# Block with a bidirectional S5 scan, gated mixing heads and routed experts

A Trainium2 kernel in Tile, and a series of changes to it. Each change is traced through the code, then its result is given.

The kernel normalizes and modulates the tokens, then runs six gated mixing heads on the PE array while a Python generator issues the S5 branch piece by piece between head units. `pull` advances that generator a few yields at a time and stops early at a yield of "pause", so the generator's yields fix where S5 instructions fall in the code order kept under `tc.manual_schedule()`. The S5 branch works in four blocks `q`: `lift_b`, `lift_c`, `turn_b`, `phasors` and `toeplitz` prepare a block, `drive` forms the recurrence's input on the PE and VectorE, `scan` runs the recurrence on VectorE, and `read` forms its output on the PE. PSUM is split into four "mm", two "tr" and two "ac" banks, and SBUF tiles share slots by tag, with the S5 tiles made with `q=q` alternating between two pools by the parity of `q`. A later phase projects, normalizes, routes tokens to sixteen experts and combines their outputs.

## The inputs

The reference program's inputs, by name, type and shape:

~~~text
x: float32 [1, 1024, 1024]
c: float32 [1, 1024]
ctx: float32 [1, 256, 1024]
c_ctx: float32 [1024]
w_ada: float32 [1, 1024, 6144]
b_ada: float32 [1, 6144]
w_in: float32 [1, 1024, 1792]
gm_ws: float32 [1, 6, 128, 128]
gm_bs: float32 [1, 6, 128]
s5_a_re: float32 [1, 2, 16, 64]
s5_a_im: float32 [1, 2, 16, 64]
s5_log_step: float32 [1, 2, 16]
s5_b_re: float32 [1, 2, 16, 64, 16]
s5_b_im: float32 [1, 2, 16, 64, 16]
s5_c_re: float32 [1, 2, 16, 16, 64]
s5_c_im: float32 [1, 2, 16, 16, 64]
s5_d: float32 [1, 16, 16]
s5_w_glu: float32 [1, 256, 256]
s5_b_glu: float32 [1, 256]
w_out: float32 [1, 1024, 1024]
ln1_g: float32 [1, 1024]
ln1_b: float32 [1, 1024]
w_router: float32 [1, 1024, 16]
moe_w_gate: float32 [1, 16, 1024, 2816]
moe_w_up: float32 [1, 16, 1024, 2816]
moe_w_down: float32 [1, 16, 2816, 1024]
ln2_g: float32 [1, 1024]
ln2_b: float32 [1, 1024]
~~~

## The kernel

This version passes the check below. Parts that the changes do not touch are left out, as marked.

~~~python
import math
from contextlib import ExitStack
import concourse.bass as bass
import concourse.tile as tile
from concourse import mybir
from concourse._compat import with_exitstack
F32 = mybir.dt.float32
F32R = mybir.dt.float32r
BF = mybir.dt.bfloat16
I32 = mybir.dt.int32
AF = mybir.ActivationFunctionType
OP = mybir.AluOpType
PSUM = bass.MemoryType.PSUM
D = 1024
SEQ = 1024
NT = SEQ // 128
E = 16
DFF = 2816
ALPHA = 2.0 ** 0.25
LN_EPS = 1e-6
MAGIC = 12582912.0
PI = math.pi
PPE = 33
PULL0 = 12
PULL1 = 2
PULL2 = 4
AHEAD = 4
SMALL = [("ident", 128), ("combo", 130), ("before", 128), ("cc", 16), ("b_ada", 48), ("gm_bs", 6), ("b_glu", 2),
         ("w_router", 128), ("dcol", 8), ("id2", 16), ("tidx", 8), ("pidx", 1), ("slots", 128)]
def bc(ap, shape):
    return ap.to_broadcast(shape)
class S5:
    def __init__(self, nc, pool, psum, psum_tr, ident, id2, dcol):
        self.nc, self.ps, self.ptr = nc, psum, psum_tr
        self.ident, self.id2, self.dcol = ident, id2, dcol
        self.half = [pool, pool]
    def more(self, pool):
        self.half[1] = pool
    def t(self, name, *shape, tag=None, q=0):
        return self.half[q % 2].tile([128, *shape], F32, name=name, tag=tag or name)
# ... lines 41 to 54 left out
    def cmul(self, o, a, b, t):
        v = self.nc.vector
        v.tensor_tensor(t[0], a[0], b[0], OP.mult)
        v.tensor_tensor(t[1], a[1], b[1], OP.mult)
        v.tensor_tensor(t[2], a[0], b[1], OP.mult)
        v.tensor_tensor(t[3], a[1], b[0], OP.mult)
        v.tensor_tensor(o[0], t[0], t[1], OP.subtract)
        v.tensor_tensor(o[1], t[2], t[3], OP.add)
    def powers(self, out, base, n, t, sq):
# ... lines 64 to 68 left out
        k, i, cur = 2, 0, base
        while k < n:
            nxt = (sq[0][:, :, i:i + 1], sq[1][:, :, i:i + 1])
            self.cmul(nxt, cur, cur, [x[:, :, 0:1] for x in t])
            m = min(k, n - k)
            self.cmul([o[:, :, k:k + m] for o in out], [o[:, :, 0:m] for o in out],
                      [bc(x, [128, 16, m]) for x in nxt], [x[:, :, 0:m] for x in t])
            cur, k, i = nxt, k + m, i + 1
            yield
        return cur
    def flip(self, out, src, n, order):
        for c in range(2):
            o = out[c].rearrange("p (q d r) k -> p q d r k", q=4, d=2)
            s = src[c].rearrange("p (q d r) k -> p q d r k", q=4, d=2)
            for d in range(2):
                x = s[:, :, d, :, 0:n]
                self.nc.vector.tensor_copy(o[:, :, d], x if order[d] > 0 else x[:, :, :, ::-1])
    def load(self, src):
        self.par = self.t("par", 4, 160, tag="z0").rearrange("p a b -> p (a b)")
        self.nc.sync.dma_start(self.par[:, 0:560], src[:, 0:560])
    def load_c(self, src):
        self.pc = self.t("pc", 512)
        self.nc.sync.dma_start(self.pc, src[:, 560:1072])
    def params(self):
        nc, v = self.nc, self.nc.vector
        par = self.par
        scr = self.t("scr", 16, 160, tag="U").rearrange("p a b -> p (a b)")
        w = scr[:, 0:384].rearrange("p (a b) -> p a b", b=16)
# ... lines 97 to 141 left out
        v.tensor_tensor(y, lm, ai, OP.mult)
        v.tensor_tensor(x, x, y, OP.subtract)
        v.tensor_tensor(fi, x, inv, OP.mult)
        yield
        self.bb = (self.t("bbr", 16, 16), self.t("bbi", 16, 16))
        self.bz = (self.t("bzr", 16, 32), self.t("bzi", 16, 32))
        self.cmul(self.bb, (bc(fr[:, :, None], [128, 16, 16]), bc(fi[:, :, None], [128, 16, 16])), (br, bi), t4)
        for i in range(2):
            v.memset(self.bz[i], 0.0)
            for gp in range(2):
                rows = slice(64 * gp, 64 * gp + 64)
                v.tensor_scalar(self.bz[i][rows, :, 16 * gp:16 * gp + 16], self.bb[i][rows], -1.0 if i else 1.0, None,
                                op0=OP.mult)
        yield
# ... lines 156 to 158 left out
        v.tensor_tensor(self.r8, x, x, OP.mult)
        yield from self.powers(pw, [x[:, :, None] for x in lam], 9, t4, sq)
        self.pa = [self.t(f"pa{i}", 16, 9) for i in range(2)]
        self.pb = [self.t(f"pb{i}", 16, 8) for i in range(2)]
# ... lines 163 to 178 left out
        yield
        w8 = yield from self.powers(pw, ph, 16, t4, sq)
        self.eb = [self.t(f"eb{i}", 16, 16) for i in range(2)]
        self.flip(self.eb, pw, 16, (1, -1))
# ... lines 183 to 186 left out
        for c in range(2):
            v.tensor_copy(b16[c], w16[c])
        yield from self.powers(pw, b16, 10, t4, sq)
        self.ea = [self.t(f"ea{i}", 16, 10) for i in range(2)]
        self.flip(self.ea, pw, 10, (1, -1))
    def tmps(self, *shape):
        n = 1
        for s in shape:
            n *= s
        r = []
        for i in range(2):
            x = self.t(f"tmp{i}", 640, tag=f"tmp{i}")[:, 0:n]
            if len(shape) == 3:
                x = x.rearrange("p (a b c) -> p a b c", a=shape[0], b=shape[1])
            elif len(shape) == 2:
                x = x.rearrange("p (a b) -> p a b", a=shape[0])
            r.append(x)
        return r
    def cmul2(self, o, a, b, t, conj=False):
        v = self.nc.vector
        v.tensor_tensor(t[0], a[0], b[0], OP.mult)
        v.tensor_tensor(t[1], a[1], b[1], OP.mult)
        yield
        v.tensor_tensor(o[0], t[0], t[1], OP.add if conj else OP.subtract)
        v.tensor_tensor(t[0], a[0], b[1], OP.mult)
        yield
        v.tensor_tensor(t[1], a[1], b[0], OP.mult)
        v.tensor_tensor(o[1], t[0], t[1], OP.subtract if conj else OP.add)
        yield
    def lift_b(self, q):
        c = slice(4 * q, 4 * q + 4)
        sh = [128, 4, 8, 16]
        self.bl = [self.t(f"bl{i}", 4, 8, 16, tag=f"bp{i}", q=q) for i in range(2)]
        yield from self.cmul2(self.bl, [bc(x[:, c, :, None], sh) for x in self.pb],
                              [bc(x[:, c, None, :], sh) for x in self.bb], self.tmps(4, 8, 16))
    def turn_b(self):
        self.blT = [self.t(f"blT{i}", 4, 128) for i in range(2)]
        for i in range(2):
            ps = self.ptr()
            for k in range(4):
                self.nc.tensor.transpose(ps[:, k * 128:(k + 1) * 128], self.bl[i][:, k].rearrange("p j h -> p (j h)"),
                                         self.ident)
            self.nc.scalar.activation(self.blT[i].rearrange("p c x -> p (c x)"), ps, AF.Copy)
    def lift_c(self, q):
        c = slice(4 * q, 4 * q + 4)
        sh = [128, 4, 9, 16]
        cri = [self.pc[:, 256 * i:256 * i + 256].rearrange("p (c h) -> p c h", h=16) for i in range(2)]
        self.cx = [self.t(f"cx{i}", 4, 9, 16, q=q) for i in range(2)]
        yield from self.cmul2(self.cx, [bc(x[:, c, :, None], sh) for x in self.pa],
                              [bc(x[:, c, None, :], sh) for x in cri], self.tmps(4, 9, 16))
    def phasors(self, q):
        c = slice(4 * q, 4 * q + 4)
        sh = [128, 4, 10, 16]
        e = [self.t(f"e{i}", 4, 160) for i in range(2)]
        yield from self.cmul2([x.rearrange("p c (a b) -> p c a b", a=10) for x in e],
                   [bc(x[:, c, :, None], sh) for x in self.ea], [bc(x[:, c, None, :], sh) for x in self.eb],
                   self.tmps(4, 10, 16))
        self.e = e
    def toeplitz(self, q, dma, tz):
        nc, v = self.nc, self.nc.vector
        t0 = self.t("t0", 2, 16, 16)[0:32]
        ps = self.ptr()
        for d in range(2):
            for r in range(2):
                cc = d * 2 + r
                for i in range(2):
                    nc.tensor.matmul(ps[0:32, cc * 128:(cc + 1) * 128], self.bz[i][:, 4 * q + cc, :],
                                     self.cx[i][:, cc, d:d + 8, :].rearrange("p b h -> p (b h)"),
                                     start=(i == 0), stop=(i == 1))
        x = ps.rearrange("p (d r b h) -> p d r b h", d=2, r=2, b=8)[0:32]
        nc.scalar.activation(t0[:, :, 7:15, :], x[:, 0], AF.Copy)
        nc.scalar.activation(t0[:, :, 0:7, :], x[:, 1, :, 0:7], AF.Copy)
        nc.scalar.activation(t0[:, :, 15, :], x[:, 1, :, 7], AF.Copy)
        yield "pause"
        v.tensor_tensor(t0[:, :, 7], t0[:, :, 7], t0[:, :, 15], OP.add)
        for r in range(2):
            v.scalar_tensor_tensor(t0[:, r, 7, :], self.id2[0:32], self.dcol[0:32, 2 * q + r:2 * q + r + 1],
                                   t0[:, r, 7, :], op0=OP.mult, op1=OP.add)
        yield "pause"
        dma(tz[q], t0.rearrange("p r b h -> p (r b h)"))
        yield "pause"
        yield "pause"
        self.T = self.t("T", 2, 2, 128, q=q)
        for gp in range(2):
            o = tz[q, 16 * gp:16 * gp + 16]
            dma(self.T[:, :, gp], bass.AP(tensor=o.tensor, offset=o.offset, ap=[[16, 8], [512, 16], [256, 2], [1, 128]]))
    def drive(self, q, u, mm):
        nc, v = self.nc, self.nc.vector
        self.z = [self.t(f"z{i}", 4, 160) for i in range(2)]
        ps = []
        for d in range(2):
            for i in range(2):
                p = (self.ptr if d else mm)()
                ps.append(p[:, 0:320].rearrange("p (r n) -> p r n", r=2))
                for r in range(2):
                    for gp in range(2):
                        rows = slice(gp * 64, gp * 64 + 64)
                        g = 4 * q + 2 * r + gp
                        w = self.blT[i][:, d * 2 + r, rows]
                        if d == 0:
                            nc.tensor.matmul(p[rows, r * 160:r * 160 + 160], w, u[:, g, :], start=True, stop=True)
                        else:
                            nc.tensor.matmul(p[rows, r * 160:r * 160 + 128], w, u[:, g, 32:160], start=True,
                                             stop=True)
                            nc.tensor.matmul(p[rows, r * 160 + 128:r * 160 + 160], w, u[:, g, 0:32], start=True,
                                             stop=True)
            yield "pause"
        for d in range(2):
            c = slice(2 * d, 2 * d + 2)
            yield from self.cmul2([x[:, c] for x in self.z], [x[:, c] for x in self.e], ps[2 * d:2 * d + 2],
                                  self.tmps(2, 160), conj=True)
    def scan(self, q):
        v = self.nc.vector
        for i in range(2):
            for c in range(4):
                z = self.z[i][:, c]
                if c >= 2:
                    z = z[:, ::-1]
                if c % 2 == 0:
                    yield
                v.tensor_tensor_scan(z, bc(self.r8[:, 4 * q + c:4 * q + c + 1], [128, 160]), z, 0.0, OP.mult, OP.add)
        self.P = [self.t(f"P{i}", 4, 128, tag=f"bp{i}", q=q) for i in range(2)]
        for d in range(2):
            c = slice(2 * d, 2 * d + 2)
            n = slice(31, 159) if d == 0 else slice(1, 129)
            er, ei = (x[:, c, n] for x in self.e)
            zr, zi = (x[:, c, n] for x in self.z)
            t = self.tmps(2, 128)
            yield
            v.tensor_tensor(t[0], er, zr, OP.mult)
            v.tensor_tensor(t[1], ei, zi, OP.mult)
            v.tensor_tensor(self.P[0][:, c], t[0], t[1], OP.subtract)
            yield
            v.tensor_tensor(t[0], er, zi, OP.mult)
            v.tensor_tensor(t[1], ei, zr, OP.mult)
            v.scalar_tensor_tensor(self.P[1][:, c], t[0], -1.0, t[1], op0=OP.mult, op1=OP.subtract)
    def read(self, q, u, mm, P, T, cx):
        nc = self.nc
        out = [mm(), mm()]
        for r in range(2):
            o = [ps[:, r * 128:(r + 1) * 128] for ps in out]
            for gp in range(2):
                g = 2 * r + gp
                nc.tensor.matmul(o[gp], u[:, 4 * q + g, 32:160], T[:, r, gp, :], start=True, stop=False)
            for d in range(2):
                cc = d * 2 + r
                for i in range(2):
                    for gp in range(2):
                        rows = slice(gp * 64, gp * 64 + 64)
                        nc.tensor.matmul(o[gp], P[i][rows, cc, :],
                                         cx[i][rows, cc, 1 - d:9 - d, :].rearrange("p b h -> p (b h)"),
                                         start=False, stop=(d == 1 and i == 1))
        return [ps[:, 0:256].rearrange("p (r i h) -> p r i h", r=2, i=8) for ps in out]
@with_exitstack
def block_kernel(ctx: ExitStack, tc: tile.TileContext, a: dict, out: bass.AP):
    nc = tc.nc
    v, act, pe, pool = nc.vector, nc.scalar, nc.tensor, nc.gpsimd
    dram = ctx.enter_context(tc.tile_pool(name="dram", bufs=1, space=bass.MemoryType.DRAM))
    K = ctx.enter_context(tc.tile_pool(name="consts", bufs=1))
    S_ = ctx.enter_context(tc.tile_pool(name="slots", bufs=1))
    ctx.enter_context(tc.manual_schedule())
    pp = tc.tile_pool(name="psum", bufs=1, space=PSUM)
    banks = {"pool": pp.__enter__(), "mm": 4, "tr": 2, "ac": 2}
    def bank(name):
        return banks["pool"].tile([128, 512], F32, name=name, bufs=banks[name])
    def mm():
        return bank("mm")
    def trp():
        return bank("tr")
    def acp():
        return bank("ac")
    x_d = a["x"].rearrange("(t p) d -> t p d", p=128)
    mix_d = dram.tile([NT, 128, 768], F32, name="mix_d")
    n2_d = dram.tile([SEQ, D], F32, name="n2_d")
    tz_d = dram.tile([4, 32, 512], F32, name="tz_d")
    g_d = dram.tile([2, D], F32, name="g_d")
    acc_d = dram.tile([SEQ, D], F32, name="acc_d")
# ... lines 364 to 366 left out
    for h in range(1, 6):
        for _ in range(2 if h < 4 else 1):
            ada_at[pair] = len(src)
            src += [a["w_ada"][8 + 2 * pair], a["w_ada"][9 + 2 * pair]]
            pair += 1
        if h < 5:
            w_at[h + 1] = len(src)
            src.append(a["w_in"][h + 2])
    wo_at = len(src)
    src += [a["w_out"][i] for i in (1, 2, 3, 0)]
    n_pre = len(src)
    seq = []
    for e in range(E):
# ... lines 380 to 390 left out
    def load_next():
        i = state["next"]
        if i >= len(src):
            return
        if i < 8:
            t = S_.tile([128, 2048], F32, name="rawa", tag="big", bufs=8)
        else:
            tag = "raw" if i < n_pre else ("raw", "wh", "wl")[(i - n_pre) % 3]
            t = S_.tile([128, 2048], F32, name="raw", tag=tag, bufs=2)
        nc.sync.dma_start(t, src[i])
        raw[i] = t
        state["next"] = i + 1
    sp = K.tile([128, a["small"].shape[1]], F32, name="sp")
# ... lines 404 to 412 left out
    mhalf = K.tile([128, 8], F32, name="mhalf")
    v.memset(mhalf, -0.5)
    def stats(x, st, mv, rstd, w=512):
        for i in range(x.shape[1] // w):
            v.bn_stats(st[:, i], x[:, i * w:(i + 1) * w])
        v.bn_aggr(mv, st)
        pool.tensor_scalar(rstd, mv[:, 1:2], LN_EPS, None, op0=OP.add)
        pool.tensor_tensor(rstd, rstd, mhalf[:, 0:1], OP.pow)
    def open_pool(name, side=None):
        c = tc.tile_pool(name=name, bufs=1, side=side) if side else tc.tile_pool(name=name, bufs=1)
        return c, c.__enter__()
    def close(c):
        c.__exit__(None, None, None)
    def row_stats(x):
        st = K.tile([128, 2, 6], F32, name="st", bufs=3)
        mv = K.tile([128, 2], F32, name="mv", bufs=3)
        rstd = K.tile([128, 1], F32, name="rstd", bufs=3)
        stats(x, st, mv, rstd)
        return mv, rstd
# ... lines 432 to 437 left out
    NI = len(items)
    tok, turned, xm = {}, {}, {}
    def tok_load(i):
        if i >= NI:
            return
        kind, t = items[i]
        xt = X_.tile([128, D], F32, name="xt", bufs=3)
        nc.sync.dma_start(xt, x_d[t] if kind == "x" else a["ctx"][t * 128:(t + 1) * 128])
        tok[i] = [xt, None]
    def tok_stats(i):
        if i < NI:
            tok[i][1] = row_stats(tok[i][0])
    def tok_norm(i):
        if i < NI:
            xt, (mv, rstd) = tok[i]
            v.tensor_scalar(xt, xt, mv[:, 0:1], rstd, op0=OP.subtract, op1=OP.mult)
    def tok_turn(i):
        if i >= NI:
            return
        xt = tok.pop(i)[0]
        turned[i] = []
        for half in range(2):
            p = trp()
            for c in range(4):
                k = 4 * half + c
                pe.transpose(p[:, c * 128:(c + 1) * 128], xt[:, k * 128:(k + 1) * 128], ident)
            turned[i].append(p)
    def take(i):
        kind, t = items[i]
        s = slice(t % 2 * 128, t % 2 * 128 + 128)
        return [x[:, :, s] for x in xm[kind, t // 2]]
    def tok_mod(i):
# ... lines 470 to 472 left out
        if t % 2 == 0:
            xm[kind, t // 2] = [S_.tile([128, 8, 256], F32R, name=n, tag="big", bufs=8) for n in ("xmH", "xmL")]
        mod = mod1[:, :, 0 if kind == "x" else 1]
        hi, lo = take(i)
        for half, p in enumerate(turned.pop(i)):
            t = X_.tile([128, 4, 128], F32, name="xmt", bufs=2)
            for c in range(4):
                k = 4 * half + c
                act.activation(t[:, c], p[:, c * 128:(c + 1) * 128], AF.Identity, scale=mod[:, 8 + k:9 + k],
                               bias=mod[:, k:k + 1])
            s = slice(4 * half, 4 * half + 4)
            act.activation(hi[:, s], t, AF.Copy)
            v.tensor_tensor(lo[:, s], t, hi[:, s].bitcast(F32), OP.subtract)
    def ada_piece(i, p):
        t = raw[i].rearrange("p (k n) -> p k n", k=8)
        for r in range(2):
            for c in range(4):
                k = 2 * c + r
                pe.matmul(p[32 * c:32 * c + 32], s_t[:, k, :], t[:, k, :], start=(r == 0), stop=(r == 1),
                          tile_position=(0, 32 * c))
    def ada_pair(i, pl, tag, bufs):
        p = mm()
        ada_piece(i, p[:, 0:256])
        ada_piece(i + 1, p[:, 256:512])
        rows = pl.tile([128, 512], F32, name="arow", tag=tag, bufs=bufs)
        act.activation(rows, p, AF.Copy)
        return rows
    def conv_w(i):
        h = S_.tile([128, 8, 256], F32R, name="wh", bufs=2)
        l = S_.tile([128, 8, 256], F32R, name="wl", bufs=2)
        t = raw[i].rearrange("p (k n) -> p k n", k=8)
        act.activation(h, t, AF.Copy)
        v.tensor_tensor(l, t, h.bitcast(F32), OP.subtract)
        return h, l
    def proj(p, xh, xl, w):
        for k in range(8):
            pe.matmul(p, xh[:, k], w[0][:, k], start=(k == 0), stop=False)
            pe.matmul(p, xh[:, k], w[1][:, k], start=False, stop=False)
            pe.matmul(p, xl[:, k], w[0][:, k], start=False, stop=(k == 7))
    zk = A_.tile([128, 8, 256], F32, name="zk")
    def z_s5(i):
        kind, t = items[i]
        if kind == "c":
            t += 6
        p = mm()
        proj(p[:, 0:256], *take(i), ws5)
        z = X_.tile([128, 256], F32, name="zs5", bufs=2)
        act.activation(z, p[:, 0:256], AF.Copy)
        pool.dma_start(zk[t * 16:(t + 1) * 16], z)
    def by_group(q, t, s):
        act.activation(t[s], zk.rearrange("p j (g h) -> p g j h", h=16)[s, 4 * q:4 * q + 4, ::-1], AF.Copy)
        return t.rearrange("p g j h -> p g (j h)")
    ctx_done, lat_done = [], []
    def s5_flow():
        yield from s5.params()
        while not ctx_done:
            yield "pause"
        U = A_.tile([128, 16, 160], F32, name="U")
        c = slice(96, 128)
        for q2 in range(2):
            zts = [by_group(2 * q2 + q, A_.tile([128, 4, 8, 16], F32, name="zt", tag=f"bp{q}"), c) for q in range(2)]
            yield "pause"
            p = trp()
            for g in range(8):
                pe.transpose(p[:, g * 32:(g + 1) * 32], zts[g // 4][c, g % 4], ident[c, c])
            act.activation(U[:, 8 * q2:8 * q2 + 8, 0:32], p[:, 0:256].rearrange("p (g c) -> p g c", g=8), AF.Copy)
        yield from s5.lift_b(0)
        yield from s5.lift_c(0)
        yield "pause"
        s5.turn_b()
        yield from s5.phasors(0)
        yield "pause"
        yield from s5.toeplitz(0, act.dma_start, tz_d)
        while not lat_done:
            yield "pause"
        for g4 in range(4):
            zt = by_group(g4, H_.tile([128, 4, 8, 16], F32, name="zt", bufs=2), slice(0, 128))
            yield "pause"
            p = trp()
            for g in range(4):
                pe.transpose(p[:, g * 128:(g + 1) * 128], zt[:, g], ident)
            act.activation(U[:, 4 * g4:4 * g4 + 4, 32:160], p.rearrange("p (g c) -> p g c", g=4), AF.Copy)
        yk = A_.tile([128, 8, 256], F32, name="yk", tag="zk")
        yield "pause"
        for q in range(4):
            yield from s5.drive(q, U, acp)
            yield from s5.scan(q)
            now = s5.P, s5.T, s5.cx
            if q < 3:
                yield from s5.lift_b(q + 1)
            yield "pause"
            r = s5.read(q, U, acp, *now)
            for gp in range(2):
                o = yk.rearrange("p i (g h) -> p g i h", g=16)[:, 4 * q + gp:4 * q + 4:2]
                act.activation(o, r[gp], AF.Gelu_apprx_tanh)
            yield
            if q < 3:
                yield from s5.lift_c(q + 1)
                s5.turn_b()
                yield from s5.phasors(q + 1)
                yield "pause"
                yield from s5.toeplitz(q + 1, act.dma_start, tz_d)
        yield "pause"
        gT = A_.tile([128, 2, SEQ], F32, name="gT", tag="U")
        for ch in range(2):
            for b in range(2):
                p = trp()
                for c in range(4):
                    pe.transpose(p[:, c * 128:(c + 1) * 128], yk[:, 4 * b + c, ch * 128:(ch + 1) * 128], ident)
                o = gT[:, ch].rearrange("p (k i) -> p i k", i=8)[:, 4 * b:4 * b + 4]
                act.activation(o, p.rearrange("p (i k) -> p i k", i=4), AF.Copy)
            yield "pause"
        while not heads_last:
            yield "pause"
        sH.append(S_.tile([128, 2, SEQ], F32R, name="sH", tag="wh", bufs=2))
        sL.append(S_.tile([128, 2, SEQ], F32R, name="sL", tag="wl", bufs=2))
        for b in range(2):
            for ch in range(2):
                p = acp()
                s = slice(512 * b, 512 * b + 512)
                for k in range(2):
                    pe.matmul(p, wglu[:, k, ch * 128:(ch + 1) * 128], gT[:, k, s], start=(k == 0), stop=(k == 1))
                sg = H_.tile([128, 512], F32, name="sg", tag="zt", bufs=2)
                act.activation(sg, p, AF.Sigmoid, bias=off["b_glu"][:, ch:ch + 1], scale=1.0)
                v.tensor_tensor(sg, sg, gT[:, ch, s], OP.mult)
                act.activation(sH[0][:, ch, s], sg, AF.Copy)
                v.tensor_tensor(sL[0][:, ch, s], sg, sH[0][:, ch, s].bitcast(F32), OP.subtract)
                yield "pause"
    sH, sL, heads_last = [], [], []
    flow = s5_flow()
    def pull(n):
        for _ in range(n):
            if next(flow, None) == "pause":
                break
    for _ in range(8):
        load_next()
    tok_load(0)
    load_next()
    tok_load(1)
    load_next()
    tok_load(2)
    s5.load_c(a["s5par"])
    s_t = K.tile([128, 8, 32], F32, name="s_t")
    v.memset(s_t, 0.0)
    act.activation(s_t[:, :, 0:2], off["cc"].rearrange("p (k c) -> p k c", c=2), AF.Silu)
    mod1 = K.tile([128, 16, 2], F32, name="mod1")
    mod2 = K.tile([128, 16], F32, name="mod2")
    pull(PULL0)
    tok_stats(0)
    pull(1)
    tok_norm(0)
    tok_stats(1)
    pull(1)
    tok_norm(1)
    cols1 = acp()
    ws = W_.tile([128, 6, 128], F32, name="ws")
    for i in range(0, 8, 2):
        rows = ada_pair(i, X_, "xmt", 2)
        for c in range(4):
            k = 2 * i + c
            pe.matmul(cols1[:, 2 * k:2 * k + 2], rows[:, c * 128:(c + 1) * 128], combo[:, 0:2], start=True, stop=True)
    tok_turn(0)
    tok_load(3)
    c1 = cols1[:, 0:32].rearrange("p (c o) -> p c o", o=2)
    v.tensor_tensor(mod1, c1, bc(bcol[:, 0:16], [128, 16, 2]), OP.add)
    v.tensor_scalar(mod1[:, 8:16], mod1[:, 8:16], 1.0, None, op0=OP.add)
    ws5 = conv_w(8)
# ... lines 640 to 643 left out
    def head_a(h, t):
        p = mm()
        proj(p[:, 0:256], *take(t + 2), wc)
        uv = W_.tile([128, 256], F32, name="uv", bufs=4)
        act.activation(uv, p[:, 0:256], AF.Gelu_apprx_tanh)
        st = W_.tile([128, 1, 6], F32, name="hst", bufs=4)
        mv = W_.tile([128, 2], F32, name="hmv", bufs=4)
        rstd = W_.tile([128, 1], F32, name="hrstd", bufs=4)
        stats(uv[:, 128:256], st, mv, rstd, 128)
        live[h, t] = uv, mv, rstd
    def head_n(h, t):
        uv, mv, rstd = live[h, t]
        v.tensor_scalar(uv[:, 128:256], uv[:, 128:256], mv[:, 0:1], rstd, op0=OP.subtract, op1=OP.mult)
    def head_b(h, t):
        uv = live.pop((h, t))[0]
        p = mm()
        pe.matmul(p[:, 0:128], ws[:, h, :], uv[:, 128:256], start=True, stop=True)
        m = W_.tile([128, 128], F32, name="mixu", bufs=4)
        v.scalar_tensor_tensor(m, p[:, 0:128], off["gm_bs"][:, h:h + 1], uv[:, 0:128], op0=OP.add, op1=OP.mult)
        stored.append((mix_d[t, :, h * 128:(h + 1) * 128], m))
    units = [(h, t) for h in range(6) for t in range(NT)]
    NU = len(units)
    def unit(i):
        if i < NU:
            head_a(*units[i])
        if 1 <= i <= NU:
            head_n(*units[i - 1])
        if 3 <= i:
            act.dma_start(*stored.pop(0))
        if 2 <= i <= NU + 1:
            head_b(*units[i - 2])
    arows = {}
    def ada_a(n):
        arows[n] = ada_pair(ada_at[n], H_, "arow", 1)
        load_next()
        load_next()
# ... lines 680 to 695 left out
    def load_row(i, row, b):
        nc.sync.dma_start(row, bc(g_d[i:i + 1], [128, D]))
        nc.sync.dma_start(b, bc(a["b_ada"][0:1, 2048 + 3072 * i:3072 + 3072 * i], [128, D]))
    wo = {}
    def conv_wo(i):
        t = raw[wo_at + i].rearrange("p (k n) -> p k n", k=2)
        h, l = [S_.tile([128, 2, D], F32R, name=n, tag="big", bufs=8) for n in ("woH", "woL")]
        act.activation(h, t, AF.Copy)
        v.tensor_tensor(l, t, h.bitcast(F32), OP.subtract)
        k = 2 * ((i + 1) % 4)
        wo[k] = h[:, 0], l[:, 0]
        wo[k + 1] = h[:, 1], l[:, 1]
    tok_mod(0)
    for i in range(NI + 1):
# ... lines 710 to 723 left out
        if i == 4:
            ctx_done.append(1)
        if i == NI - 1:
            wn = conv_w(10)
            load_next()
        pull(1 if i < 3 else PULL1)
    lat_done.append(1)
    close(px)
    ph, H_ = open_pool("s5more", "right")
    s5.more(H_)
    wglu = H_.tile([128, 2, 256], F32, name="wglu")
    nc.sync.dma_start(wglu, a["w_glu"])
    n_ada = 0
    for i in range(NT, NU):
# ... lines 738 to 740 left out
        unit(i)
        if h < 4 and t in (0, 3) or h >= 4 and t == 0:
            ada_a(n_ada)
            n_ada += 1
        if n_ada - 1 in arows and t in (1, 4):
            ada_b(n_ada - 1)
        if t == 6 and h + 1 < 6:
            wn = conv_w(w_at[h + 1])
            load_next()
        if h == 5:
            heads_last.append(1)
            if t in (2, 4, 6):
                conv_wo(t // 2 - 1)
                load_next()
        pull(PULL2)
    for i in range(3):
        unit(NU + i)
    for _ in flow:
        pass
    conv_wo(3)
    close(ph)
    close(pa)
    close(pw)
    pb, B_ = open_pool("phaseB")
    lg = K.tile([128, NT, E], F32, name="lg")
    loaded = {}
    def b_load(t):
        ml = B_.tile([128, 768], F32, name="ml", bufs=3)
        nc.sync.dma_start(ml, mix_d[t])
        xt = B_.tile([128, D], F32, name="xr", bufs=3)
        nc.sync.dma_start(xt, x_d[t])
        loaded[t] = ml, xt
    mixT = {}
    def b_tr(t):
        ml = loaded[t][0]
        mh = B_.tile([128, 6, 128], F32R, name="mh", bufs=2)
        mL = B_.tile([128, 6, 128], F32R, name="mL", bufs=2)
        for c0, n in ((0, 4), (4, 2)):
            p = trp()
            for c in range(n):
                pe.transpose(p[:, c * 128:(c + 1) * 128], ml[:, (c0 + c) * 128:(c0 + c + 1) * 128], ident)
            x = p[:, 0:n * 128].rearrange("p (c k) -> p c k", c=n)
            act.activation(mh[:, c0:c0 + n], x, AF.Copy)
            v.tensor_tensor(mL[:, c0:c0 + n], x, mh[:, c0:c0 + n].bitcast(F32), OP.subtract)
        mixT[t] = mh, mL
    live_r, live_n, live_h = {}, {}, {}
    def b_mm(t):
        mh, mL = mixT.pop(t)
        s = slice(t * 128, (t + 1) * 128)
        out = []
        for half in range(2):
            n = slice(512 * half, 512 * half + 512)
            p = mm()
            for i, k in enumerate((2, 3, 4, 5, 6, 7, 0, 1)):
                xh, xl = (sH[0][:, k, s], sL[0][:, k, s]) if k < 2 else (mh[:, k - 2], mL[:, k - 2])
                wh, wl = wo[k]
                pe.matmul(p, xh, wh[:, n], start=(i == 0), stop=False)
                pe.matmul(p, xh, wl[:, n], start=False, stop=False)
                pe.matmul(p, xl, wh[:, n], start=False, stop=(i == 7))
            out.append(p)
        return out
    def b_res(t, half, p):
        if half == 0:
            live_r[t] = [B_.tile([128, D], F32, name="r", bufs=2), None]
        r = live_r[t][0]
        n = slice(512 * half, 512 * half + 512)
        v.tensor_tensor(r[:, n], p[half], g1row[:, n], OP.mult)
        if half:
            v.scalar_tensor_tensor(r, loaded.pop(t)[1], ALPHA, r, op0=OP.mult, op1=OP.add)
            live_r[t][1] = row_stats(r)
    def b_ln(t):
        r, (mv, rstd) = live_r[t]
        v.scalar_tensor_tensor(r, r, mv[:, 0:1], l1g, op0=OP.subtract, op1=OP.mult)
        v.scalar_tensor_tensor(r, r, rstd, l1b, op0=OP.mult, op1=OP.add)
        st = B_.tile([128, D], F32, name="accst", bufs=2)
        act.activation(st, r, AF.Copy, scale=ALPHA)
        pool.dma_start(acc_d[t * 128:(t + 1) * 128], st)
        live_r[t][1] = row_stats(r)
    def b_norm(t):
        r, (mv, rstd) = live_r.pop(t)
        n2 = B_.tile([128, D], F32, name="n2", bufs=2)
        v.tensor_scalar(n2, r, mv[:, 0:1], rstd, op0=OP.subtract, op1=OP.mult)
        pool.dma_start(n2_d[t * 128:(t + 1) * 128], n2)
        live_n[t] = n2
    def b_route_a(t):
        n2 = live_n.pop(t)
        hT = B_.tile([128, 8, 128], F32, name="hT", bufs=2)
# ... lines 828 to 837 left out
    def b_route_b(t):
        hT = live_h.pop(t)
        p = acp()
        for k in range(8):
            pe.matmul(p[:, 0:E], hT[:, k], w_r[:, k], start=(k == 0), stop=(k == 7))
        act.activation(lg[:, t], p[:, 0:E], AF.Copy)
    b_load(0)
    g1row = B_.tile([128, D], F32, name="g1row")
    brow = B_.tile([128, D], F32, name="brow")
    load_row(0, g1row, brow)
    b_load(1)
    l1g = B_.tile([128, D], F32, name="l1g")
    l1b = B_.tile([128, D], F32, name="l1b")
# ... lines 851 to 880 left out
    C_ = ctx.enter_context(tc.tile_pool(name="phaseC", bufs=1))
    banks = {"pool": ctx.enter_context(tc.tile_pool(name="psumC", bufs=1, space=PSUM)), "mm": 3, "tr": 2, "ac": 2,
# ... lines 883 to 885 left out
    mx = C_.tile([128, NT, 1], F32, name="mx")
    aff = C_.tile([128, NT, E], F32, name="aff")
# ... lines 888 to 893 left out
    aux = C_.tile([128, NT, E, 5], BF, name="aux")
    res = C_.tile([128, NT, E], F32, name="res")
# ... lines 896 to 904 left out
    ones1 = C_.tile([128, 1], BF, name="ones1")
    v.memset(ones1, 1.0)
    route = {}
    def route_flow(e):
        row = C_.tile([128, NT, 128], F32, name="affrow", bufs=1)
# ... lines 910 to 917 left out
        for c in range(NT):
            gt = C_.tile([128, NT + 1, 128], BF, name="gt", bufs=2)
# ... lines 920 to 928 left out
        rk = C_.tile([128, NT], F32, name="rk", bufs=1)
        v.tensor_copy(rk, p[:, 0:NT])
        oh = C_.tile([128, NT, 128], BF, name="oh", bufs=1)
# ... lines 932 to 937 left out
        ax = C_.tile([128, 8], F32, name="ax", bufs=2)
        v.tensor_copy(ax[:, 0:5], p[:, 0:5])
        idx = C_.tile([128, 1], I32, name="idx", bufs=2)
# ... lines 941 to 943 left out
        xg = C_.tile([128, D], F32, name="xg", bufs=1)
# ... lines 945 to 948 left out
        XH = C_.tile([128, 8, 128], F32R, name="XH", bufs=2)
        XL = C_.tile([128, 8, 128], F32R, name="XL", bufs=2)
        for half in range(2):
# ... lines 952 to 955 left out
            t = C_.tile([128, 4, 128], F32, name="xgt", tag="arow", bufs=2)
# ... lines 957 to 967 left out
    def conv_next():
# ... lines 969 to 972 left out
        if (cpos[0] - 1) % 6 < 4:
            h, l = [S_.tile([128, 2048], F32R, name=n, tag="big", bufs=8) for n in ("eh", "el")]
        else:
            h, l = [C_.tile([128, 2048], F32R, name=n, tag="more", bufs=4) for n in ("eh", "el")]
# ... lines 977 to 980 left out
    def hidden_t(n):
        hs = cur.pop(("hid", n))
        nk = 4 if n < 5 else 2
        p = trp()
        for c in range(nk):
            pe.transpose(p[:, c * 128:(c + 1) * 128], hs[:, c * 128:(c + 1) * 128], ident)
        tH = C_.tile([128, 512], F32R, name="tH", bufs=2)
        tL = C_.tile([128, 512], F32R, name="tL", bufs=2)
        act.activation(tH[:, 0:nk * 128], p[:, 0:nk * 128], AF.Copy)
        v.tensor_tensor(tL[:, 0:nk * 128], p[:, 0:nk * 128], tH[:, 0:nk * 128].bitcast(F32), OP.subtract)
        cur["t", n] = tH, tL
# ... lines 992 to 998 left out
    g2row = C_.tile([128, D], F32, name="g2row")
    brow = C_.tile([128, D], F32, name="brow", tag="yt")
# ... lines 1001 to 1004 left out
    for i, (e, n, kind, j, _) in enumerate(seq):
# ... lines 1006 to 1015 left out
        if kind in "gu":
# ... lines 1017 to 1028 left out
            if k == 7 and kind == "g":
                hs = C_.tile([128, 512], F32, name="hs", bufs=2)
# ... lines 1031 to 1036 left out
        else:
# ... lines 1038 to 1051 left out
            if n == 5:
                if e == 0:
                    v.tensor_tensor(g2row, g2row, brow, OP.add)
                yt = C_.tile([128, D], F32, name="yt", bufs=1)
# ... lines 1056 to 1066 left out
    l2g = C_.tile([128, D], F32, name="l2g", tag="affrow")
    l2b = C_.tile([128, D], F32, name="l2b", tag="xg")
# ... lines 1069 to 1073 left out
    for t in range(NT):
        r = S_.tile([128, 2 * D], F32, name="fin", tag="big", bufs=8)[:, 0:D]
# ... lines 1076 to 1078 left out
    for t in range(NT + 1):
        if t < NT:
            st = C_.tile([128, 2, 6], F32, name="fst", bufs=3)
            mv = C_.tile([128, 2], F32, name="fmv", bufs=3)
            rstd = C_.tile([128, 1], F32, name="frstd", bufs=3)
# ... lines 1084 to 1091 left out
def kernel(**inputs):
# ... lines 1093 to 1100 left out
    def kp(w):
        return w.reshape(-1, 128, w.shape[1]).transpose(1, 0, 2)
    def split(w, n):
        p, k, m = w.shape
        return w.reshape(p, k, m // n, n).transpose(2, 0, 1, 3).reshape(m // n, p, k * n)
# ... lines 1106 to 1121 left out
    def cols(m):
        m = m.reshape(2, 4, 2, 2, 64, *m.shape[3:])
        m = _np.moveaxis(m, (3, 4, 1, 0, 2), (0, 1, 2, 3, 4))
        return m.reshape(128, -1)
# ... lines 1126 to 1137 left out
    id2[0:32] = _np.tile(_np.eye(16, dtype=f32), (2, 1))
# ... lines 1139 to 1173 left out
    for name, x in arr.items():
        x = con(x)
        arrays[f"in_{name}"] = x
        args[name] = nc.dram_tensor(f"in_{name}", x.shape, _mybir.dt.from_np(x.dtype), kind="ExternalInput").ap()
    o = nc.dram_tensor("out_0", (1, SEQ, D), _mybir.dt.float32, kind="ExternalOutput").ap()
# ... lines 1179 to 1183 left out
~~~

## The check

Each version is built for the chip and then run in the instruction-level simulator with its race detector on. The run must end, and the outputs must be finite and agree with the reference within bounds. A version can fail by a data race (a PSUM bank conflict among them), a semaphore race, a deadlock, NaN or inf, wrong values, a read of memory that it has not written, or a refusal by the build. The simulator fills memory that was never written with NaN and refuses most reads of bytes that still belong to an earlier tile. Tile gives a tile its slot at its first write; tiles of one tag take their slots in the order in which the code first writes them, while other ready work may be reordered; a deadlock over slots is found when the kernel is built.

## Change 1, to the kernel above

~~~diff
--- before.py
+++ after.py
@@ -290,7 +290,7 @@
                                              stop=True)
                             nc.tensor.matmul(p[rows, r * 160 + 128:r * 160 + 160], w, u[:, g, 0:32], start=True,
                                              stop=True)
-            yield "pause"
+        yield "pause"
         for d in range(2):
             c = slice(2 * d, 2 * d + 2)
             yield from self.cmul2([x[:, c] for x in self.z], [x[:, c] for x in self.e], ps[2 * d:2 * d + 2],
~~~

The two pauses in `drive`, one after each direction's matmuls, become a single pause after all four PSUM tiles have been filled. Two things are to be checked: whether the two "ac" and two "tr" banks that `drive` fills stay its own until `cmul2` has read them, and whether work issued by the main loop around the pause can still get its PSUM slots without a cycle of waits.

`drive` calls `(self.ptr if d else mm)()` twice per direction. Its `mm` argument is `acp`, so direction 0 fills both "ac" banks and direction 1 both "tr" banks. Their readers are the products in the two `cmul2` calls, on `ps[2 * d:2 * d + 2]`. In the generator the next `acp` stands in `read` and the next "tr" tile in `turn_b`, or after block 3 in the `gT` transposes; all come after `scan`, hence after those products. One generator issues all S5 work, so no other S5 code runs at the pause. No main-loop code printed for this phase takes "ac" or "tr" (the body of `ada_b` is left out), so the four banks stay with `drive`.

At the pause `pull` breaks and the main loop issues its unit. `head_a`, `head_b` and `ada_pair` take `mm()` of the main loop, a tag of four banks, none held by `drive`. The kernel above already returns to the main loop with all four tiles filled, at its pause after direction 1; only the earlier return, with two filled, is gone. The `cmul2` products need `self.e` and matmuls already issued, and no result of a unit, so no wait leads back.

Verdict: it passes the check.

Result: the version passed the check.

## Change 2, to the kernel above

~~~diff
--- before.py
+++ after.py
@@ -312,11 +312,11 @@
             er, ei = (x[:, c, n] for x in self.e)
             zr, zi = (x[:, c, n] for x in self.z)
             t = self.tmps(2, 128)
-            yield
             v.tensor_tensor(t[0], er, zr, OP.mult)
             v.tensor_tensor(t[1], ei, zi, OP.mult)
             v.tensor_tensor(self.P[0][:, c], t[0], t[1], OP.subtract)
             yield
+            t = self.tmps(2, 128)
             v.tensor_tensor(t[0], er, zi, OP.mult)
             v.tensor_tensor(t[1], ei, zr, OP.mult)
             v.scalar_tensor_tensor(self.P[1][:, c], t[0], -1.0, t[1], op0=OP.mult, op1=OP.subtract)
~~~

In `scan` the yield ahead of the first products is removed, and the second pair of products takes a fresh pair of tiles from `tmps`. Two things are to be checked: whether the new `tmp0` and `tmp1` are first written only after the subtract into `self.P[0]` has read the old ones, and whether the tiles of tags `bp0` and `bp1` are free when `self.P` is first written.

The first pair's last reader is `v.tensor_tensor(self.P[0][:, c], t[0], t[1], OP.subtract)`. The second pair's first write, `v.tensor_tensor(t[0], er, zi, OP.mult)`, comes later in the code on the same engine, and a slot is taken at the first write. That write therefore waits only for instructions already ahead of it. Direction 1 calls `tmps` again, and its first write follows the `v.scalar_tensor_tensor` into `self.P[1]` that reads direction 0's second pair. One generator makes every `tmps` call, so nobody takes these tags at the yield.

`self.P` of block `q` lies in `self.half[q % 2]` under `bp0` and `bp1`. The previous owner there is `self.bl` of the same `q`; its readers are the transposes of `turn_b`, issued before `phasors(q)`, `toeplitz(q)` and `drive(q)`, hence before `scan(q)`. `lift_b(q + 1)`, issued between `scan(q)` and `read`, uses the other half, which `s5.more(H_)` has by then made a separate pool. The tags are free at the first write and stay with `self.P` until `read`.

Verdict: it passes the check.

Result: the version passed the check.

## Change 3, to the kernel above

This one passes the check and is taken as given; some later changes start from it.

~~~diff
--- before.py
+++ after.py
@@ -23,7 +23,7 @@
 PPE = 33
 PULL0 = 12
 PULL1 = 2
-PULL2 = 4
+PULL2 = 2, 2
 AHEAD = 4
 SMALL = [("ident", 128), ("combo", 130), ("before", 128), ("cc", 16), ("b_ada", 48), ("gm_bs", 6), ("b_glu", 2),
          ("w_router", 128), ("dcol", 8), ("id2", 16), ("tidx", 8), ("pidx", 1), ("slots", 128)]
@@ -523,11 +523,23 @@
         act.activation(t[s], zk.rearrange("p j (g h) -> p g j h", h=16)[s, 4 * q:4 * q + 4, ::-1], AF.Copy)
         return t.rearrange("p g j h -> p g (j h)")
     ctx_done, lat_done = [], []
-    def s5_flow():
+    ready, read = [], []
+    def lifted(q):
+        yield from s5.lift_b(q)
+        yield from s5.lift_c(q)
+        while q and not scanned[q - 1:]:
+            yield "pause"
+        s5.turn_b()
+        yield from s5.phasors(q)
+        yield "pause"
+        yield from s5.toeplitz(q, act.dma_start, tz_d)
+        ready.append((s5.T, s5.cx))
+    def lift_flow():
         yield from s5.params()
         while not ctx_done:
             yield "pause"
         U = A_.tile([128, 16, 160], F32, name="U")
+        u.append(U)
         c = slice(96, 128)
         for q2 in range(2):
             zts = [by_group(2 * q2 + q, A_.tile([128, 4, 8, 16], F32, name="zt", tag=f"bp{q}"), c) for q in range(2)]
@@ -536,42 +548,44 @@
             for g in range(8):
                 pe.transpose(p[:, g * 32:(g + 1) * 32], zts[g // 4][c, g % 4], ident[c, c])
             act.activation(U[:, 8 * q2:8 * q2 + 8, 0:32], p[:, 0:256].rearrange("p (g c) -> p g c", g=8), AF.Copy)
-        yield from s5.lift_b(0)
-        yield from s5.lift_c(0)
-        yield "pause"
-        s5.turn_b()
-        yield from s5.phasors(0)
-        yield "pause"
-        yield from s5.toeplitz(0, act.dma_start, tz_d)
+        yield from lifted(0)
         while not lat_done:
             yield "pause"
-        for g4 in range(4):
-            zt = by_group(g4, H_.tile([128, 4, 8, 16], F32, name="zt", bufs=2), slice(0, 128))
+        for q in range(1, 4):
+            while len(read) < q - 1:
+                yield "pause"
+            yield from lifted(q)
+    u, scanned = [], []
+    def s5_flow():
+        while not lat_done or not u:
             yield "pause"
-            p = trp()
-            for g in range(4):
-                pe.transpose(p[:, g * 128:(g + 1) * 128], zt[:, g], ident)
-            act.activation(U[:, 4 * g4:4 * g4 + 4, 32:160], p.rearrange("p (g c) -> p g c", g=4), AF.Copy)
+        U = u[0]
+        for q2 in range(2):
+            zts = [by_group(2 * q2 + q, H_.tile([128, 4, 8, 16], F32, name="zt", bufs=2), slice(0, 128))
+                   for q in range(2)]
+            yield "pause"
+            for q in range(2):
+                p = trp()
+                for g in range(4):
+                    pe.transpose(p[:, g * 128:(g + 1) * 128], zts[q][:, g], ident)
+                g4 = 8 * q2 + 4 * q
+                act.activation(U[:, g4:g4 + 4, 32:160], p.rearrange("p (g c) -> p g c", g=4), AF.Copy)
         yk = A_.tile([128, 8, 256], F32, name="yk", tag="zk")
         yield "pause"
         for q in range(4):
+            while len(ready) <= q:
+                yield "pause"
             yield from s5.drive(q, U, acp)
             yield from s5.scan(q)
-            now = s5.P, s5.T, s5.cx
-            if q < 3:
-                yield from s5.lift_b(q + 1)
+            scanned.append(q)
+            P = s5.P
             yield "pause"
-            r = s5.read(q, U, acp, *now)
+            r = s5.read(q, U, acp, P, *ready[q])
+            read.append(q)
             for gp in range(2):
                 o = yk.rearrange("p i (g h) -> p g i h", g=16)[:, 4 * q + gp:4 * q + 4:2]
                 act.activation(o, r[gp], AF.Gelu_apprx_tanh)
             yield
-            if q < 3:
-                yield from s5.lift_c(q + 1)
-                s5.turn_b()
-                yield from s5.phasors(q + 1)
-                yield "pause"
-                yield from s5.toeplitz(q + 1, act.dma_start, tz_d)
         yield "pause"
         gT = A_.tile([128, 2, SEQ], F32, name="gT", tag="U")
         for ch in range(2):
@@ -599,11 +613,12 @@
                 v.tensor_tensor(sL[0][:, ch, s], sg, sH[0][:, ch, s].bitcast(F32), OP.subtract)
                 yield "pause"
     sH, sL, heads_last = [], [], []
-    flow = s5_flow()
-    def pull(n):
-        for _ in range(n):
-            if next(flow, None) == "pause":
-                break
+    flows = [lift_flow(), s5_flow()]
+    def pull(*n):
+        for f, k in zip(flows, n):
+            for _ in range(k):
+                if next(f, None) == "pause":
+                    break
     for _ in range(8):
         load_next()
     tok_load(0)
@@ -752,11 +767,11 @@
             if t in (2, 4, 6):
                 conv_wo(t // 2 - 1)
                 load_next()
-        pull(PULL2)
+        pull(*PULL2)
     for i in range(3):
         unit(NU + i)
-    for _ in flow:
-        pass
+    for _ in flows[1]:
+        pull(9)
     conv_wo(3)
     close(ph)
     close(pa)
~~~

## Change 4, on top of change 3

~~~diff
--- before.py
+++ after.py
@@ -202,14 +202,15 @@
                 x = x.rearrange("p (a b) -> p a b", a=shape[0])
             r.append(x)
         return r
-    def cmul2(self, o, a, b, t, conj=False):
+    def cmul2(self, o, a, b, shape, conj=False):
         v = self.nc.vector
+        t = self.tmps(*shape)
         v.tensor_tensor(t[0], a[0], b[0], OP.mult)
         v.tensor_tensor(t[1], a[1], b[1], OP.mult)
-        yield
         v.tensor_tensor(o[0], t[0], t[1], OP.add if conj else OP.subtract)
+        yield
+        t = self.tmps(*shape)
         v.tensor_tensor(t[0], a[0], b[1], OP.mult)
-        yield
         v.tensor_tensor(t[1], a[1], b[0], OP.mult)
         v.tensor_tensor(o[1], t[0], t[1], OP.subtract if conj else OP.add)
         yield
@@ -218,7 +219,7 @@
         sh = [128, 4, 8, 16]
         self.bl = [self.t(f"bl{i}", 4, 8, 16, tag=f"bp{i}", q=q) for i in range(2)]
         yield from self.cmul2(self.bl, [bc(x[:, c, :, None], sh) for x in self.pb],
-                              [bc(x[:, c, None, :], sh) for x in self.bb], self.tmps(4, 8, 16))
+                              [bc(x[:, c, None, :], sh) for x in self.bb], (4, 8, 16))
     def turn_b(self):
         self.blT = [self.t(f"blT{i}", 4, 128) for i in range(2)]
         for i in range(2):
@@ -233,14 +234,14 @@
         cri = [self.pc[:, 256 * i:256 * i + 256].rearrange("p (c h) -> p c h", h=16) for i in range(2)]
         self.cx = [self.t(f"cx{i}", 4, 9, 16, q=q) for i in range(2)]
         yield from self.cmul2(self.cx, [bc(x[:, c, :, None], sh) for x in self.pa],
-                              [bc(x[:, c, None, :], sh) for x in cri], self.tmps(4, 9, 16))
+                              [bc(x[:, c, None, :], sh) for x in cri], (4, 9, 16))
     def phasors(self, q):
         c = slice(4 * q, 4 * q + 4)
         sh = [128, 4, 10, 16]
         e = [self.t(f"e{i}", 4, 160) for i in range(2)]
         yield from self.cmul2([x.rearrange("p c (a b) -> p c a b", a=10) for x in e],
                    [bc(x[:, c, :, None], sh) for x in self.ea], [bc(x[:, c, None, :], sh) for x in self.eb],
-                   self.tmps(4, 10, 16))
+                   (4, 10, 16))
         self.e = e
     def toeplitz(self, q, dma, tz):
         nc, v = self.nc, self.nc.vector
@@ -290,11 +291,11 @@
                                              stop=True)
                             nc.tensor.matmul(p[rows, r * 160 + 128:r * 160 + 160], w, u[:, g, 0:32], start=True,
                                              stop=True)
-            yield "pause"
+        yield "pause"
         for d in range(2):
             c = slice(2 * d, 2 * d + 2)
             yield from self.cmul2([x[:, c] for x in self.z], [x[:, c] for x in self.e], ps[2 * d:2 * d + 2],
-                                  self.tmps(2, 160), conj=True)
+                                  (2, 160), conj=True)
     def scan(self, q):
         v = self.nc.vector
         for i in range(2):
@@ -312,7 +313,6 @@
             er, ei = (x[:, c, n] for x in self.e)
             zr, zi = (x[:, c, n] for x in self.z)
             t = self.tmps(2, 128)
-            yield
             v.tensor_tensor(t[0], er, zr, OP.mult)
             v.tensor_tensor(t[1], ei, zi, OP.mult)
             v.tensor_tensor(self.P[0][:, c], t[0], t[1], OP.subtract)
~~~

`cmul2` now takes its own temporaries, a fresh pair for each output part, while `drive` pauses once and `scan` loses a yield. Two things are to be checked: whether the `tmp0` and `tmp1` that `scan` keeps across its remaining yield are not re-taken by `lift_flow` meanwhile, and whether the four PSUM tiles of `drive` stay valid across its one pause until `cmul2` reads them.

Each part of `cmul2` calls `tmps`, writes the pair and reads it into `o[0]` or `o[1]` before yielding. Only `scan` keeps a pair over a yield. `s5_flow` enters `drive(q)` after `ready` holds block `q`; in the step of that append, for `q` below 3, `lift_flow` finds its `len(read)` wait met and enters `lifted(q + 1)`, whose `lift_b` and `lift_c` have four yields, two pulls at two steps each. `s5_flow` passes one pause, four `cmul2` yields and four scan yields, five pulls, before the products in `scan`. By then `lift_flow` stands at `while q and not scanned[q - 1:]`, which opens only after `scan(q)` returns. In the drain every `s5_flow` step is followed by up to nine of `lift_flow`, which only finish `toeplitz(3)` and make no `tmps` call. The kept pair is not re-taken.

`drive` fills two "ac" and two "tr" banks before its pause. `lift_flow` takes "tr" in `turn_b` and `toeplitz`, both behind that `scanned` wait; "ac" is next taken by `read`, after `scan`. `head_a`, `head_b` and `ada_pair` take `mm()` (the body of `ada_b` is left out). Both `cmul2` calls therefore read the tiles that the matmuls filled.

Verdict: it passes the check.

Result: the version passed the check.

## Change 5, on top of change 4

~~~diff
--- before.py
+++ after.py
@@ -87,7 +87,7 @@
         self.par = self.t("par", 4, 160, tag="z0").rearrange("p a b -> p (a b)")
         self.nc.sync.dma_start(self.par[:, 0:560], src[:, 0:560])
     def load_c(self, src):
-        self.pc = self.t("pc", 512)
+        self.pc = self.t("pc", 2, 256).rearrange("p a b -> p (a b)")
         self.nc.sync.dma_start(self.pc, src[:, 560:1072])
     def params(self):
         nc, v = self.nc, self.nc.vector
@@ -317,9 +317,11 @@
             v.tensor_tensor(t[1], ei, zi, OP.mult)
             v.tensor_tensor(self.P[0][:, c], t[0], t[1], OP.subtract)
             yield
+            t = self.tmps(2, 128)
             v.tensor_tensor(t[0], er, zi, OP.mult)
             v.tensor_tensor(t[1], ei, zr, OP.mult)
             v.scalar_tensor_tensor(self.P[1][:, c], t[0], -1.0, t[1], op0=OP.mult, op1=OP.subtract)
+            yield
     def read(self, q, u, mm, P, T, cx):
         nc = self.nc
         out = [mm(), mm()]
~~~

The `pc` tile is allocated as 2 by 256 and flattened, and `scan` takes fresh temporaries after its yield and yields again after each direction. Two things are to be checked: whether the flattened `pc` gives the DMA and `lift_c` the same 512 columns as before, and whether no tile from `tmps` in `scan` is used after a yield at which `lift_flow` may take that tag.

`self.t("pc", 2, 256)` is [128, 2, 256] in fp32, 2048 bytes per partition, as [128, 512] was. `rearrange("p a b -> p (a b)")` maps element (a, b) to column 256 * a + b, contiguous. The DMA writes `self.pc` from `src[:, 560:1072]`, 512 columns for 512. `lift_c` slices `self.pc[:, 256 * i:256 * i + 256]` for `i` of 0 and 1, which are the two rows of `a`. The columns are the same.

In `scan` each direction writes a pair, reads it in the subtract into `self.P[0]`, and yields. It then calls `tmps`, writes the new pair, reads it in the `v.scalar_tensor_tensor` into `self.P[1]`, and yields. At either yield the pair's last reader has been issued. `cmul2` in `lift_flow` also reads each pair before its yield, so each first write on a tag follows the last read of the previous tile on VectorE, whichever flow runs next. The closing yields delay direction 1's products and `scanned.append(q)`, which still follows the last write of `self.P`.

Verdict: it passes the check.

Result: the version passed the check.

## Change 6, on top of change 4

~~~diff
--- before.py
+++ after.py
@@ -317,9 +317,11 @@
             v.tensor_tensor(t[1], ei, zi, OP.mult)
             v.tensor_tensor(self.P[0][:, c], t[0], t[1], OP.subtract)
             yield
+            t = self.tmps(2, 128)
             v.tensor_tensor(t[0], er, zi, OP.mult)
             v.tensor_tensor(t[1], ei, zr, OP.mult)
             v.scalar_tensor_tensor(self.P[1][:, c], t[0], -1.0, t[1], op0=OP.mult, op1=OP.subtract)
+            yield
     def read(self, q, u, mm, P, T, cx):
         nc = self.nc
         out = [mm(), mm()]
~~~

`scan` takes a second pair of temporaries after its inner yield and yields once more at the end of each direction. Two things are to be checked: whether every `tmp0` and `tmp1` tile in `scan` has its last use before the yield that follows its first write, and whether `self.P` keeps its `bp0` and `bp1` slots across the added yields until `read` has used it.

Per direction `scan` has two pairs. The first is written by two products and read by the subtract into `self.P[0]`, then comes the inner `yield`. The second is made by the new `t = self.tmps(2, 128)`, written by two products and read by the `v.scalar_tensor_tensor` into `self.P[1]`, then comes the closing `yield`. All of these run on VectorE in code order. No pair has a use beyond the yield that follows its first write, so a first write by either flow waits only for reads already issued.

`self.P` of block `q` takes `bp0` and `bp1` in `self.half[q % 2]`, after `turn_b(q)` has read `self.bl` there. At the added yields `lift_flow` has at most block `q + 1` in hand, in the other half. The next taker in this half, for `q` of 0 and 1, is `lift_b(q + 2)`. For blocks 2 and 3 `lift_flow` first passes `while len(read) < q - 1`, which asks for one and two entries, so `read.append` for block 0 or 1 comes first. That append stands after the matmuls of `s5.read`, so `self.P` keeps its slots until they have used it.

Verdict: it passes the check.

Result: the version passed the check.

## Change 7, on top of change 3

~~~diff
--- before.py
+++ after.py
@@ -290,7 +290,7 @@
                                              stop=True)
                             nc.tensor.matmul(p[rows, r * 160 + 128:r * 160 + 160], w, u[:, g, 0:32], start=True,
                                              stop=True)
-            yield "pause"
+        yield "pause"
         for d in range(2):
             c = slice(2 * d, 2 * d + 2)
             yield from self.cmul2([x[:, c] for x in self.z], [x[:, c] for x in self.e], ps[2 * d:2 * d + 2],
@@ -317,9 +317,11 @@
             v.tensor_tensor(t[1], ei, zi, OP.mult)
             v.tensor_tensor(self.P[0][:, c], t[0], t[1], OP.subtract)
             yield
+            t = self.tmps(2, 128)
             v.tensor_tensor(t[0], er, zi, OP.mult)
             v.tensor_tensor(t[1], ei, zr, OP.mult)
             v.scalar_tensor_tensor(self.P[1][:, c], t[0], -1.0, t[1], op0=OP.mult, op1=OP.subtract)
+            yield
     def read(self, q, u, mm, P, T, cx):
         nc = self.nc
         out = [mm(), mm()]
~~~

`drive` pauses once instead of twice, and `scan` takes fresh temporaries after its yield and yields after each direction; `cmul2` still keeps one pair across its yields. Two things are to be checked: whether `self.P` is complete before `scanned` lets `lifted` continue, and whether the `cmul2` calls of `drive` and of `lift_flow` never hold `tmp0` and `tmp1` at the same time.

`scan` writes `self.P` for both directions before its closing `yield`, and `scanned.append(q)` follows `yield from s5.scan(q)`. `lifted` continues only behind the last write, so that place holds.

`cmul2` uses one pair across two yields, and `tmp0` has one slot. From `ctx_done` at `i == 4`, `lift_flow` spends at least eleven pulls before `ready.append`, at most seven of them before the heads; `s5_flow` has three pauses, so it is waiting at `while len(ready) <= q`. In the pull of the append `lift_flow` reaches the second yield of `lift_b(1)`, and `s5_flow` issues `drive(0)` to its single pause. In the next pull `lift_flow` ends `lift_b(1)` and writes the pair of `lift_c(1)`; `s5_flow` issues the first product of `drive`'s `cmul2`, into a new `tmp0`.

That write needs the slot of `lift_c(1)`, whose remaining uses are issued one pull later, behind it on VectorE, a strict FIFO by the Trainium skill's PSUM page. Each waits for the other. `head_n` and the subtract of `conv_w` stall behind on VectorE, `head_b` and later `ada_piece` matmuls with them, so "raw" tiles are not released and `load_next` finds both slots held.

Verdict: it deadlocks.

Result: the version deadlocked.

~~~text
DeadlockException: Deadlock detected!
Tile raw_1953 (needed by I-1954, InstDMACopy from kernel.py::402) is waiting for a slot of tag 'raw' (without tag= or offset=, a tile's tag is its name) of pool 'slots' (bufs=2); all of that tag's slots are held by raw_1766, raw_1768.
Tile tmp0_1903 (needed by I-1905, InstTensorTensor from kernel.py::207) is waiting for a slot of tag 'tmp0' (without tag= or offset=, a tile's tag is its name) of pool 's5' (bufs=1); all of that tag's slots are held by tmp0_1899.
If the tiles on a line above must be live at the same time, raise bufs= for their tag or give some of them another tag.
  line 1196, in kernel: with _tile.TileContext(nc) as tc:
~~~
